# A change to a kernel

A Trainium2 kernel in raw Bass. Each change is traced through the code before it is run; then its result is given, and at the end why.

## The inputs

From the reference program:

~~~python
D_MODEL = 1024
BATCH = 1
SEQ = 256
DEPTH = 2
MEM_LEN = 256
MIX_WIDTH = D_MODEL
HG_WIDTH = MIX_WIDTH // 2
HG_HEADS = 4
HG_DK = HG_WIDTH // HG_HEADS
HG_DV = HG_WIDTH // HG_HEADS
HG_CHUNK = 64
ATT_WIDTH = MIX_WIDTH - HG_WIDTH
ATT_HEADS = 8
ATT_DH = ATT_WIDTH // ATT_HEADS
DILATED_PATTERNS = ((128, 1), (512, 4), (2048, 16))
ROPE_THETA = 10000.0
X_HEADS = 4
X_DH = D_MODEL // X_HEADS
N_GROUPS = 4
EXPERTS_PER_GROUP = 4
N_EXPERTS = N_GROUPS * EXPERTS_PER_GROUP
TOP_K_IN_GROUP = 2
EXPERT_FF = 512
NORM_EPS = 1e-6
IN_PROJ_WIDTH = 4 * HG_WIDTH + 3 * ATT_WIDTH
IN_SPLITS = (HG_WIDTH, 2 * HG_WIDTH, 3 * HG_WIDTH, 4 * HG_WIDTH,
             4 * HG_WIDTH + ATT_WIDTH, 4 * HG_WIDTH + 2 * ATT_WIDTH)
kernel_name = 'hybrid_hgrn2_dilated_attn_hmoe'
F32 = jnp.float32
_drawn_inputs = setup_inputs
def setup_inputs(seed: int = 0) -> dict:
    key = jax.random.key(seed)
    ks = jax.random.split(key, 24)
    def w(k, shape, fan_in):
        return jax.random.normal(k, shape, F32) * (fan_in ** -0.5)
    def gain(k, shape):
        return 1.0 + 0.02 * jax.random.normal(k, shape, F32)
    return {
        'x': jax.random.normal(ks[0], (BATCH, SEQ, D_MODEL), F32),
        'mem': jax.random.normal(ks[1], (BATCH, MEM_LEN, D_MODEL), F32),
        'positions': (jnp.arange(SEQ, dtype=jnp.int32)[None, :]
                      + jax.random.randint(ks[2], (BATCH, 1), 0, 4096, dtype=jnp.int32)),
        'norm_mix': gain(ks[3], (DEPTH, D_MODEL)),
        'w_in': w(ks[4], (DEPTH, D_MODEL, IN_PROJ_WIDTH), D_MODEL),
        'hg_lower_bounds': 1.0 + 0.1 * jax.random.normal(ks[5], (DEPTH, HG_WIDTH), F32),
        'hg_out_norm': gain(ks[6], (DEPTH, HG_WIDTH)),
        'w_out': w(ks[7], (DEPTH, MIX_WIDTH, D_MODEL), MIX_WIDTH),
        'norm_cross': gain(ks[8], (DEPTH, D_MODEL)),
        'norm_mem': gain(ks[9], (DEPTH, D_MODEL)),
        'wq_x': w(ks[10], (DEPTH, D_MODEL, D_MODEL), D_MODEL),
        'wkv_x': w(ks[11], (DEPTH, D_MODEL, 2 * D_MODEL), D_MODEL),
        'wo_x': w(ks[12], (DEPTH, D_MODEL, D_MODEL), D_MODEL),
        'norm_ffn': gain(ks[13], (DEPTH, D_MODEL)),
        'w_router_group': w(ks[14], (DEPTH, D_MODEL, N_GROUPS), D_MODEL),
        'w_router_expert': w(ks[15], (DEPTH, D_MODEL, N_EXPERTS), D_MODEL),
        'w_gate': w(ks[16], (DEPTH, N_EXPERTS, D_MODEL, EXPERT_FF), D_MODEL),
        'w_up': w(ks[17], (DEPTH, N_EXPERTS, D_MODEL, EXPERT_FF), D_MODEL),
        'w_down': w(ks[18], (DEPTH, N_EXPERTS, EXPERT_FF, D_MODEL), EXPERT_FF),
        'norm_final': gain(ks[19], (D_MODEL,)),
    }
def setup_inputs(seed=0):
    import zlib
    import numpy as np
    out = dict(_drawn_inputs(seed))
    spreads = {}
    factors = {'norm_cross': 4.041, 'norm_mem': 3.051, 'norm_final': 2.844}
    for name, (base, spread) in spreads.items():
        noise = np.random.default_rng([zlib.crc32(name.encode()), seed]).standard_normal(out[name].shape)
        drawn = base * np.exp(spread * noise) if base else spread * noise
        out[name] = __import__('jax').numpy.asarray(drawn.astype(out[name].dtype))
    for name, factor in factors.items():
        out[name] = (out[name] * factor).astype(out[name].dtype)
    return out
~~~

## The kernel

This version passes the check below. Parts that the changes do not touch are left out, as marked.

~~~python
import math
from contextlib import ExitStack
import numpy as np
import concourse.bass as bass
from concourse import mybir
P = 128
ALU = mybir.AluOpType
ACT = mybir.ActivationFunctionType
F32 = mybir.dt.float32
I32 = mybir.dt.int32
BF16 = mybir.dt.bfloat16
AX = mybir.AxisListType.X
D = 1024
C = D // P
T = 256
M = T // P
DEPTH = 2
HG_HEADS = 4
ATT_HEADS = 8
DH = 64
X_HEADS = 4
X_DH = D // X_HEADS
N_GROUPS = 4
N_EXPERTS = 16
FF = 512
W = 512
NEG = -1.0e30
EPS = 1e-6
ROPE_THETA = 10000.0
SLOTS = 7
LATE, KEYS, WORK = SLOTS, SLOTS + 1, SLOTS + 2
MORE_SLOTS = [{4: WORK}, {0: LATE, 5: KEYS, 6: WORK}]
UNITS = ["k0", "k1", "v0", "v1", "hf", "hq", "hi", "av", "hg", "aq", "ak", "o0", "o1", "q0", "q1", "p0", "p1"]
SUMS, Q_SUMS, P_SUMS = "sums", "qsums", "psums"
ALL_SUMS = (SUMS, Q_SUMS, P_SUMS)
# ... lines 36 to 41 stand in the diff
           [("aq0", "D")], [("aq1", "D")], [("ak0", "D")], [("ak1", "D")]]
def job_list():
    quarters = [(m, c) for m in range(M) for c in range(2)]
    jobs = [(f"t1_{m}{c}", "D") for m, c in quarters]
    jobs += [(f"{name}{k}", "A") for name in ("hf", "hq") for k in range(2)]
    jobs += FIRST_SEVENTHS
    for j, some in enumerate(BETWEEN):
        jobs += some + [(f"lev{j}_{m}", "D") for m in range(M)]
    jobs += [("m4", "D")] + [(f"{name}{m}", "A") for name in ("qT", "kT") for m in range(M)]
    jobs += [("cross", "D")]
    jobs += [(f"hp{m}", "D") for m in range(M)]
    jobs += [(f"s{k}", "D") for k in range(6)] + [(f"t2_{m}", "A") for m in range(M)]
    jobs += [(f"et{k}", "DA"[k % 2]) for k in range(6)]
    jobs += [("ap0", "D"), ("ap1", "A")]
    jobs += [(f"wo{n}{m}", "D") for m in range(M) for n in range(2)]
    jobs += [("t3_00", "D"), ("t3_01", "D"), ("q_1", "A"), ("t3_10", "D"), ("t3_11", "D"), ("q_2", "D"), ("q_6", "A"), ("q_5", "A"), ("q_7", "D"), ("q_3", "D"), ("sx01", "A"), ("sx00", "A"),
             ("q_4", "A"), ("sx10", "A"), ("sx11", "A")]
    jobs += [(f"pt0{jb}", "D") for jb in range(2)] + [("px0", "D"), ("px1", "A")]
    jobs += [(f"pt1{jb}", "D") for jb in range(2)] + [("p_1", "D"), ("px2", "D"), ("px3", "A")]
    jobs += [(f"p_{i}", "D") for i in (7, 6, 5, 4)]
    jobs += [("t5_00", "D"), ("t5_01", "D"), ("p_2", "D"), ("rt0", "D"), ("rank0", "D"), ("p_3", "D"), ("t5_10", "D"), ("t5_11", "D"), ("rt1", "D")]
    return jobs + [("rank", "D")]
JOBS = job_list()
NAMES = [n for n, _ in JOBS]
NJ = len(JOBS)
EMPTIER = dict(JOBS)
NTH = {n: sum(w == EMPTIER[n] for _, w in JOBS[:i + 1]) for i, (n, _) in enumerate(JOBS)}
EMPTIED = {w: sum(x == w for _, x in JOBS) for w in "AD"}
# ... lines 70 to 72 left out
def bank_plan(more):
    bank_of, before, free, begun = {}, {}, [(i % 8, None) for i in range(1, 9)], set()
# ... lines 75 to 77 left out
    for name in NAMES + more:
# ... lines 79 to 81 left out
        if name in more:
            free.sort(key=lambda bank: bank[0] in FIRST_ROWS)
        if name in ONTO:
            bank_of[name], before[name] = bank_of[ONTO[name]], ONTO[name]
        elif name not in begun:
# ... lines 87 to 94 left out
def unit_places():
    order = []
    for layer in range(DEPTH):
# ... lines 98 to 104 left out
        order += [(layer, key, more.get(j % n)) for j, key in enumerate(EXPERT_UNITS)]
    places, at, tenants = {}, 0, {}
    for layer, key, slot in order:
        if slot in ALL_SUMS:
            slot = places[layer, slot][0]
        elif slot is None:
            slot, at = at % SLOTS, at + 1
        had = tenants.setdefault(slot, [])
        places[layer, key] = slot, sum(k not in ALL_SUMS for _, k in had) + 1, had[-1] if had else None
        had.append((layer, key))
    return places
PLACES = unit_places()
# ... lines 117 to 132 left out
def routed_counts(layer):
    names = [(0, "first0"), (0, "first1"), (0, "half")]
    for p in range(PAIRS):
# ... lines 136 to 139 left out
        rows = [(p, "rows0"), (p, "rows1")] if p + 1 < PAIRS else []
        names += (rows + acts if rows_first(layer, p) else acts + rows) + [(p, "weights"), (p, "down0"), (p, "down1")]
        if not put_off(layer, p):
            names += [(p, f"out{n}{m}") for n, m in out_order(p)]
    return {name: i + 1 for i, name in enumerate(names)}
# ... lines 145 to 153 left out
def trunk(nc, x_in, mem_in, pos_in, inv_in, gains_in, og_in, w_mix, w_router, w_experts, nf_in, out):
    ctx = ExitStack()
    with ctx:
# ... lines 157 to 162 left out
        xs = sb("xs", [P, M, D])
# ... lines 164 to 171 left out
        work = sb("work", [P, 4, HG_HEADS * T])
        S = late[:, 2 * M * W:3 * M * W].rearrange("p (m a t) -> p m a t", m=M, a=HG_HEADS)
        PT = sb("PT", [P, 3, ATT_HEADS, P])
        S01 = PT[:, 2, 0:HG_HEADS, :]
# ... lines 176 to 178 left out
        lev = sb("lev", [P, 8, P])
# ... lines 180 to 191 left out
        before = sb("before", [P, P], BF16)
        ones = sb("ones", [P, P], BF16)
        chosen = sb("chosen", [P, M, N_EXPERTS], BF16)
        Q = work[:, 0, :].rearrange("p (a t) -> p a t", a=HG_HEADS)
        K = work[:, 1, :].rearrange("p (a t) -> p a t", a=HG_HEADS)
        F = work[:, 2, :].rearrange("p (a t) -> p a t", a=HG_HEADS)
        TOT = work[:, 3, :].rearrange("p (a t) -> p a t", a=HG_HEADS)
# ... lines 199 to 219 left out
        banks = [ctx.enter_context(nc.psum_tensor(f"bank{i}", [P, W], F32)) for i in range(8)]
        loaded = [[sem(f"loaded{s}_{half}") for half in range(2)] for s in range(SLOTS + 3)]
        last_loaded = [[sem(f"last_loaded{s}_{c}") for c in range(4)] for s in range(2, 6)]
# ... lines 223 to 246 left out
        q_done = sem("q_done")
        k_done = sem("k_done")
# ... lines 249 to 286 left out
        r_sent = per_layer("r_sent")
        r_loaded = [[sem(f"r_loaded{l}_{q}") for q in range(2)] for l in range(DEPTH)]
        dve_chain, pool_chain, act_chain = sem("dve_chain"), sem("pool_chain"), sem("act_chain")
        fin_done, out_done = sem("fin_done"), sem("out_done")
        def bank(name):
            return banks[BANK[name]]
# ... lines 293 to 296 left out
            eng.wait_ge(empt[who], L * EMPTIED[who] + NTH[name])
        def slot_view(slot):
            if slot < SLOTS:
                return ring[:, slot, :]
            return {LATE: late[:, :], KEYS: keys[:, :, :, :].rearrange("p a c t -> p (a c t)"), WORK: E}[slot]
        def unit(name, L=0):
            return slot_view(PLACES[L, name][0]).rearrange("p (c n) -> p c n", c=C)
        def wait_loaded(eng, L, key, half):
            slot, nth, _ = PLACES[L, key]
            eng.wait_ge(loaded[slot][half], 16 * nth)
        def wait_free(eng, L, key, half=1):
            slot, _, had = PLACES[L, key]
            if had is None or slot >= SLOTS and had[0] != L:
                if slot >= SLOTS:
                    wait_job(eng, L, {LATE: "ap1", KEYS: "sx11", WORK: "pt11"}[slot])
                return
            l, old = had
            if isinstance(old, tuple):
                first = (3 * PAIRS + 1) * l + 1
                eng.wait_ge(slots_read, first + (0 if half == 0 and old in ((0, 0), (0, 1)) else 3 * old[0] + old[1] // 2 + 1))
            elif old in UNITS[:KV_UNITS]:
# ... lines 318 to 323 stand in the diff
        final_gain = lev[:, :, :].rearrange("p a t -> p (a t)")
        router = og[:, 0:C * (N_GROUPS + N_EXPERTS)].rearrange("p (c n) -> p c n", c=C)
        kv_unit = late[:, 0:C * W].rearrange("p (c n) -> p c n", c=C)
        tots = []
        off = 0
        for j in range(1, 7):
            tots.append(TOT[:, :, off:off + (T >> j)])
            off += T >> j
        def token_sums(i):
            return xs[:, :, :].rearrange("p m (i c t) -> p (m i) c t", c=4, t=P)[:, i, :, :]
        def rows_block(m, k):
            return hT[:, 4 * k:4 * k + 4, m * P:(m + 1) * P]
        def weight_block(L, name, k):
            return unit(name, L)[:, 4 * k:4 * k + 4, :]
        def q_block(L, m, n):
            return QxT[:, 4 * n:4 * n + 4, m * P:(m + 1) * P]
        def q_found(name):
            return bank(name)[:, :].rearrange("p (n t) -> p n t", t=P)
        def last(L):
            return L == DEPTH - 1
        spare_of = [Vx if last(L) else xs for L in range(DEPTH)]
# ... lines 345 to 362 left out
        sloti = wsm[:, 220:224].bitcast(I32)
        base16 = wsm[:, 224:240]
        mostf = wsm[:, 240:241]
        most = wsm[:, 241:242].bitcast(I32)
# ... lines 367 to 374 left out
        rows = [rot[:, 0:D], rot[:, D:2 * D]]
# ... lines 376 to 387 left out
        def either_way(eng, L, routed, dense, routed_first=None, routed_last=None, dense_first=None, dense_last=None):
            eng.wait_ge(flag_done, L + 1)
            fullest = eng.value_load(most[0:1, 0:1], min_val=0, max_val=T)
            with eng.If(fullest > CAP):
                if dense_first:
                    dense_first()
                for p in range(PAIRS):
                    dense(p)
                if dense_last:
                    dense_last()
            with eng.Else():
                if routed_first:
                    routed_first()
                for p in range(PAIRS):
                    routed(p)
                if routed_last:
                    routed_last()
        block = ctx.enter_context(nc.Block())
        @block.sync
        def _(sp):
# ... lines 408 to 415 left out
            for L in range(DEPTH):
                for u, name in enumerate(UNITS):
                    if L == 0 and u == 2:
                        sp.dma_start(x[:, :, :], x_in.rearrange("(m p) d -> p m d", p=P)).then_inc(x_loaded, 16)
                    if L and u < KV_UNITS:
                        continue
# ... lines 422 to 426 left out
                for i, key in enumerate(EXPERT_UNITS):
                    slot, _, had = PLACES[L, key]
# ... lines 429 to 433 left out
                    elif had == (L, (0, 1)):
                        continue
                    elif last(L) and key[0] >= PAIRS // 2:
                        if key[1] % 2:
                            continue
# ... lines 439 to 445 left out
                        else:
                            for c in range(4):
                                for each in two:
                                    part = slice(c * D, (c + 1) * D)
# ... lines 450 to 454 left out
        def _(pe):
# ... lines 456 to 458 left out
            def open_bank(L, name):
                if BANK_BEFORE[name]:
                    wait_emptied(pe, L, BANK_BEFORE[name])
                else:
                    pe.wait_ge(kv_emptied, BANK[name] + 1 if L == 0 else 8 * L + (8 if BANK[name] == 0 else LOOP_KV))
                return banks[BANK[name]]
            def close(ins):
                ins.then_inc(job_done, 1)
            def transposes(L, name, src, rows=P):
                b = open_bank(L, name)
                for k, s in enumerate(src):
                    last = nc.tensor.transpose(b[:, k * P:(k + 1) * P], s, ident[:, :])
                close(last)
            def by_columns(src, m, c2):
                return [src[:, m, (4 * c2 + k) * P:(4 * c2 + k + 1) * P] for k in range(4)]
            def project(L, name, lhs, m, w):
                b = open_bank(L, name)
                for c in range(C):
                    last = nc.tensor.matmul(b[:, :], lhs[:, c, m * P:(m + 1) * P], w[:, c, :], start=(c == 0), stop=(c == C - 1))
                close(last)
            def project_T(L, name, rhs, w, n2, halves=()):
                b = open_bank(L, name)
# ... lines 481 to 486 left out
                close(last)
# ... lines 488 to 508 left out
            for _ in range(14):
                nc.tensor.matmul(banks[0][:, 0:P], ident[:, :], ident[:, :], start=True, stop=True)
            memrow = E[:, 0:M * D].rearrange("p (m d) -> p m d", m=M)
            for m in range(M):
                pe.wait_ge(mem_scaled, m + 1)
                for c2 in range(2):
                    b = banks[4 + 2 * m + c2]
                    for k, s in enumerate(by_columns(memrow, m, c2)):
# ... lines 517 to 519 left out
            def layers_from(L, sums_read=None):
# ... lines 521 to 545 left out
                def seventh(name):
# ... lines 547 to 550 left out
                        "m4": (rows_block(1, 1), 0, weight_block(L, "hi", 0), 7)}[name]
                    if name in ("m1", "m2"):
                        wait_loaded(pe, L, "hi", int(name[1]) - 1)
                    if name == "m3":
                        wait_unit(L, "av")
                    if sums_at:
                        pe.wait_ge(token_sum, 4 * L + sums_at)
                    if weights_at:
                        pe.wait_ge(weight_sum, 7 * L + weights_at)
                    b = open_bank(L, name)
                    for c in range(4):
                        last = nc.tensor.matmul(b[:, :], rows_at[:, c, :], weights[:, c, :], start=(c == 0), stop=(c == 3))
                    close(last)
                for name, _ in FIRST_SEVENTHS:
                    seventh(name)
                for j, some in enumerate(BETWEEN):
                    for name, _ in some:
                        if name[0] == "m":
                            seventh(name)
                        else:
                            rows_by(name)
# ... lines 572 to 577 stand in the diff
                        if j >= 2:
# ... lines 579 to 586 stand in the diff
                    for m in range(M):
                        pe.wait_ge(rot_done, 4 * L + 2 * w + m + 1)
                        rr = rot[:, (2 * w + m) * W:(2 * w + m + 1) * W]
                        transposes(L, f"{name}{m}", [rr[:, k * P:(k + 1) * P] for k in range(4)])
                pe.wait_ge(q_done, 16 * L + 16)
                pe.wait_ge(k_done, 14 * L + 14)
                b = open_bank(L, "cross")
                for a in range(HG_HEADS):
                    last = nc.tensor.matmul(b[:, a * P:(a + 1) * P], K[:, a, 0:P], Q[:, a, P:T], start=True, stop=True)
                close(last)
                wait_emptied(pe, L, "lev7_1")
                wait_emptied(pe, L, "m4")
                for m in range(M):
                    if m:
                        wait_emptied(pe, L, "cross")
                    b = open_bank(L, f"hp{m}")
                    for a in range(HG_HEADS):
                        o = b[:, a * P:(a + 1) * P]
                        last = nc.tensor.matmul(o, S[:, m, a, :], hi[:, m, a * P:(a + 1) * P], start=True, stop=(m == 0))
                        if m:
                            last = nc.tensor.matmul(o, S01[:, a, :], hi[:, 0, a * P:(a + 1) * P], start=False, stop=True)
                    close(last)
                def two_scores(k):
                    m, even = SCORES[k]
                    n = (m + 1) * P
                    held_banks = [open_bank(L, f"s{k + u}") for u in range(2)]
                    for i, h in enumerate(even):
                        g = h // 2
                        for u, b in enumerate(held_banks):
                            last = nc.tensor.matmul(b[:, i * n:(i + 1) * n], attT[64 * u:64 * u + 64, g, m * P:(m + 1) * P],
                                                    attT[64 * u:64 * u + 64, 4 + g, 0:n], start=True, stop=True)
                            if i + 1 == len(even):
                                close(last)
# ... lines 620 to 630 left out
                def values(g):
                    b = open_bank(L, f"ap{g}")
# ... lines 633 to 641 left out
                    close(last)
# ... lines 643 to 648 left out
                def first_half(name, n, m):
                    if m == 0:
                        wait_unit(L, f"{name[0]}{n}")
                    held[name[1:], n, m] = open_bank(L, f"{name[1:]}{n}{m}")
# ... lines 653 to 672 left out
                for i, (n, m) in enumerate(outputs):
                    if i == 0:
# ... lines 675 to 677 left out
                        close(rows_out("owo", n, m, range(6, C)))
                    else:
                        close(rows_out("owo", n, m, range(4, C)))
                def q_seventh(name):
# ... lines 682 to 693 left out
                    b = open_bank(L, name)
# ... lines 695 to 698 left out
                    close(last)
# ... lines 700 to 706 left out
                def memory_scores(g, m, ready):
                    wait_emptied(pe, L, ready)
                    b = open_bank(L, f"sx{g}{m}")
# ... lines 710 to 714 left out
                    close(last)
# ... lines 716 to 719 left out
                def memory_values(g):
                    wait_emptied(pe, L, f"pt{g}1")
                    for h in (2 * g, 2 * g + 1):
                        b = open_bank(L, f"px{h}")
# ... lines 724 to 728 left out
                        close(last)
# ... lines 730 to 737 left out
                def p_seventh(name, chunks=range(4)):
# ... lines 739 to 751 left out
                    b = open_bank(L, name) if chunks[0] == 0 else bank(name)
# ... lines 753 to 755 left out
                    if chunks[-1] == 3:
                        close(last)
# ... lines 758 to 762 left out
                def logits(m):
                    if m == 0:
                        pe.wait_ge(router_loaded, 16 * (L + 1))
                    b = open_bank(L, f"rt{m}")
# ... lines 767 to 770 left out
                    close(last)
# ... lines 772 to 782 left out
                b = open_bank(L, "rank0")
                close(nc.tensor.matmul(b[:, 0:NE], before[:, :], chosen[:, 0, :], start=True, stop=True))
# ... lines 785 to 813 left out
                b = open_bank(L, "rank")
                nc.tensor.matmul(b[:, 0:NE], before[:, :], chosen[:, 1, :], start=True, stop=True)
                nc.tensor.matmul(b[:, NE:2 * NE], ones[:, :], chosen[:, 0, :], start=True, stop=False)
                close(nc.tensor.matmul(b[:, NE:2 * NE], ones[:, :], chosen[:, 1, :], start=False, stop=True))
# ... lines 818 to 821 left out
                def fill(p, s, quarters=range(4)):
                    for q in quarters:
                        if L + 1 == DEPTH and p + 1 == PAIRS and s >= 2:
                            pe.wait_ge(last_loaded[s - 2][q], 16)
                        elif q % 2 == 0:
# ... lines 827 to 854 left out
                def rows_transposes(p, c2):
# ... lines 856 to 859 left out
                    for k in range(4):
                        last = nc.tensor.transpose(banks[c2][:, k * P:(k + 1) * P], rows[p % 2][:, (4 * c2 + k) * P:(4 * c2 + k + 1) * P], ident[:, :])
# ... lines 862 to 903 left out
                def routed(p):
# ... lines 905 to 915 left out
                def dense(p):
# ... lines 917 to 944 left out
                with pe.If(fullest <= CAP):
                    for p in range(PAIRS):
                        routed(p)
                    if L + 1 < DEPTH:
                        layers_from(L + 1, lambda: pe.wait_ge(r_added[L], 4 * PAIRS + 4))
                with pe.Else():
                    if L + 1 < DEPTH:
                        pe.wait_ge(kv_emptied, 8 + ROUTER_KV)
                    for p in range(PAIRS):
                        dense(p)
# ... lines 955 to 961 left out
        def _(act):
# ... lines 963 to 976 left out
            with nc.allow_non_contiguous_dma(reason="small vectors, once"):
                act.dma_start(early[:, 0:M].bitcast(I32), pos_in.rearrange("(m p) -> p m", p=P)).then_inc(angles_loaded, 16)
# ... lines 979 to 982 left out
            act.dma_start(by_slot.rearrange("(g p) d -> p g d", p=P), S[:, :, :, :].rearrange("p m a t -> p (m a t)").unsqueeze(1).to_broadcast([P, PAIRS, D]))\
# ... lines 984 to 1001 left out
            for L in range(DEPTH):
# ... lines 1003 to 1005 left out
                def empty(name, dst, func=ACT.Copy, scale=1.0, view=None):
                    wait_job(act, L, name)
                    src = bank(name)[:, :] if view is None else view
                    nc.scalar.activation(dst, src, func, scale=scale).then_inc(empt["A"], 1)
                def halves(name):
                    return bank(name)[:, :].rearrange("p (a t) -> p a t", a=2)
# ... lines 1012 to 1034 left out
                for k in range(2):
                    empty(f"hq{k}", Q[:, 2 * k:2 * k + 2, :], view=halves(f"hq{k}"))
                wait_job(act, L, "m1")
                nc.scalar.activation(hi[:, 1, :], bank("m1")[:, :], ACT.Copy)
                empty("m1", hi[:, 0, :])
                for m in range(M):
                    wait_job(act, L, f"hg{m}")
                    nc.scalar.activation(gg[:, m, :], bank(f"hg{m}")[:, :], ACT.Exp, scale=-1.0).then_inc(gate_exp, 1)
                for w, name in enumerate(("qT", "kT")):
                    for m in range(M):
                        empty(f"{name}{m}", attT[:, 4 * w:4 * w + 4, m * P:(m + 1) * P], scale=(DH ** -0.5 if w == 0 else 1.0),
                              view=bank(f"{name}{m}")[:, :].rearrange("p (g t) -> p g t", t=P))
                for m in range(M):
                    wait_job(act, L, f"hp{m}")
                    nc.scalar.activation(rot[:, m * W:(m + 1) * W], bank(f"hp{m}")[:, :], ACT.Square).then_inc(hsq_done, 1)
                for m in range(M):
                    empty(f"t2_{m}", hT[:, 0:4, m * P:(m + 1) * P], view=bank(f"t2_{m}")[:, :].rearrange("p (c t) -> p c t", c=4))
                act.dma_start(og[:, 0:C * (N_GROUPS + N_EXPERTS)], w_router[L, :, :]).then_inc(router_loaded, 16)
                at = 0
                for k, (m, heads) in enumerate(SCORES):
# ... lines 1055 to 1061 left out
                for k in (1, 3, 5):
                    empty(f"et{k}", shares_to(k), view=bank(f"et{k}")[:, :].rearrange("p (h t) -> p h t", t=P))
                empty("ap1", hT[:, 6:8, :], view=halves("ap1"))
# ... lines 1065 to 1071 left out
                for name, m, n in (("q_1", 0, 1), ("q_6", 0, 0), ("q_5", 1, 0)):
                    empty(name, q_block(L, m, n), view=q_found(name))
                for k, (g, m) in enumerate(SX_ORDER):
                    if k == 2:
                        empty("q_4", q_block(L, 1, 1), view=q_found("q_4"))
                    act.wait_ge(xmax_done, 4 * L + k + 1)
                    for i in range(2):
                        h = 2 * g + i
                        last = nc.scalar.activation(Px[:, m, h, :], bank(f"sx{g}{m}")[:, i * T:(i + 1) * T], ACT.Exp,
                                                    bias=xmx[:, m, h:h + 1], scale=X_DH ** -0.5, accum_out=xden[:, m, h:h + 1])
                    last.then_inc(empt["A"], 1)
                for h in (1, 3):
                    empty(f"px{h}", hT[:, 2 * h:2 * h + 2, :], view=halves(f"px{h}"))
                squares(6 * L + 4, ("p_4", "p_3"))
                act.wait_ge(lmax_done, 2 * L + 1)
                for m in range(M):
                    last = nc.scalar.activation(lexp[:, m, :], pad8[:, m, 0:N_GROUPS], ACT.Exp, bias=ngmx[:, m:m + 1],
                                                scale=rstd[:, m:m + 1], accum_out=gsum[:, m:m + 1])
                last.then_inc(lexp_done, 1)
                act.wait_ge(lmax_done, 2 * L + 2)
                for m in range(M):
                    last = nc.scalar.activation(e2[:, m:m + 1], e2[:, m:m + 1], ACT.Exp, scale=rstd[:, m:m + 1])
                last.then_inc(lexp_done, 1)
                if L + 1 < DEPTH:
                    for i in range(ROUTER_KV):
# ... lines 1097 to 1106 stand in the diff
                def routed(p):
# ... lines 1108 to 1114 stand in the diff
                        nc.scalar.activation(ractT_of[L][:, 2 * half:2 * half + 2, :], banks[ACT_BANK[half]][:, 0:2 * P].rearrange("p (c t) -> p c t", c=2),
                                             ACT.Copy).then_inc(r_evac[L], 1)
                    act.wait_ge(r_jobs[L], ROUTED[L][p, "weights"])
                    nc.scalar.activation(gatedT, banks[7][:, 0:M * P].rearrange("p (m t) -> p m t", m=M), ACT.Copy).then_inc(r_evac[L], 1)
                    if p + 3 < PAIRS:
                        load_rows(p + 3)
                    for n in range(2):
                        act.wait_ge(r_jobs[L], ROUTED[L][p, f"down{n}"])
                        nc.scalar.activation(yrows[:, n * W:(n + 1) * W], banks[5 + n][:, :], ACT.Copy).then_inc(r_evac[L], 1)
                    act.sem_inc(slots_read, 1)
                    if L + 1 < DEPTH and ROUTER_KV + p < LOOP_KV:
                        next_kv(ROUTER_KV + p, banks[0])
                def dense(p):
                    n4 = 4 * p + 4
                    for b2 in range(2):
                        for m in range(M):
                            act.wait_ge(d_jobs[L], DENSE_JOBS * p + 10 * b2 + m + 1)
                            act.wait_ge(d_act[L], n4 + 2 * b2)
                            nc.scalar.activation(gexp_of[L][:, m, :], banks[m][:, :], ACT.Exp, scale=minus_rstd[:, m:m + 1]).then_inc(d_gexp[L], 1)
                        for m in range(M):
                            act.wait_ge(d_jobs[L], DENSE_JOBS * p + 10 * b2 + 4 + 3 * m + 1)
                            nc.scalar.activation(actT[:, :, :], banks[4][:, :].rearrange("p (c t) -> p c t", c=4), ACT.Copy)\
                              .then_inc(d_actT[L], 1)
                def dense_last():
# ... lines 1139 to 1145 stand in the diff
                    act.wait_ge(fin_done, 2 * m + n + 1)
                    act.dma_start(out[m * P:(m + 1) * P, n * W:(n + 1) * W], xs[:, m, n * W:(n + 1) * W]).then_inc(out_done, 16)
            act.wait_ge(out_done, 16 * 2 * M)
        @block.gpsimd
        def _(pool):
            chain = Chain(pool, pool_chain)
            link = chain.link
            nc.gpsimd.memset(sm[:, :], 0.0).then_inc(zeroed, 1)
            pool.wait_ge(zeroed, 1)
            nc.gpsimd.iota(PT[:, 0, 0, :].bitcast(I32), pattern=[[1, P]], base=P, channel_multiplier=-1)
            nc.gpsimd.iota(PT[:, 1, 0, :].bitcast(I32), pattern=[[1, P]], base=0, channel_multiplier=0)
            nc.gpsimd.iota(PT[:, 1, 1, :].bitcast(I32), pattern=[[0, P]], base=0, channel_multiplier=1).then_inc(iota_done, 1)
            nc.gpsimd.iota(io16, pattern=[[1, N_EXPERTS]], base=0, channel_multiplier=0, allow_small_or_imprecise_dtypes=True)\
              .then_inc(iota_done, 1)
            nc.gpsimd.iota(columns[:, :], pattern=[[1, P]], base=0, channel_multiplier=0, allow_small_or_imprecise_dtypes=True)
            link(nc.gpsimd.memset(expo, -0.5))
            nc.gpsimd.memset(ident[:, :], 0.0).then_inc(ident_done, 1)
            pool.wait_ge(ident_done, 1)
            nc.gpsimd.affine_select(out=ident[:, :], in_=ident[:, :], compare_op=ALU.not_equal, fill=1.0, base=0,
                                    pattern=[[-1, P]], channel_multiplier=1).then_inc(ident_done, 1)
            nc.gpsimd.memset(pad8[:, :, :], NEG)
            nc.gpsimd.memset(S[:, :, :, :], 0.0).then_inc(zeroed, 1)
# ... lines 1168 to 1177 left out
            for l in range(1, DEPTH):
                nc.gpsimd.tensor_tensor(memT[:, :, :], memT[:, :, :], gains[:, l, 16:24].unsqueeze(2).to_broadcast([P, C, T]), ALU.mult)\
                  .then_inc(memg_done, 1)
            for L in range(DEPTH):
# ... lines 1182 to 1188 left out
                if L:
                    pool.wait_ge(kv_done, 8 * L + 8)
                    nc.gpsimd.memset(S[:, :, :, :], 0.0).then_inc(late_reset, 1)
# ... lines 1192 to 1213 left out
                for j in range(7):
                    h = 1 << j
                    tj = [F] + tots
                    for m in range(M):
                        kv = K[:, :, m * P:(m + 1) * P].rearrange("p a (b u i) -> p a b u i", u=2, i=h)[:, :, :, 0, :]
                        tv = tj[j][:, :, m * (P // h):(m + 1) * (P // h)].rearrange("p a (b u) -> p a b u", u=2)[:, :, :, 1]
                        wait_job(pool, L, f"lev{j + 1}_{m}")
                        nc.gpsimd.tensor_tensor(kv, kv, tv.unsqueeze(3).to_broadcast([P, HG_HEADS, P // (2 * h), h]), ALU.mult)\
                          .then_inc(k_done, 1)
                        pool.wait_ge(k_done, 14 * L + 2 * j + m + 1)
# ... lines 1224 to 1226 left out
                for m in range(M):
                    pool.wait_ge(hms_done, 2 * L + m + 1)
                    root(hrs[:, m, :], hss[:, m, :], P, HG_HEADS).then_inc(hrs_done, 1)
# ... lines 1230 to 1233 left out
                with pool.If(fullest <= CAP):
                    pool.wait_ge(rows_zeroed, 16)
                    pool.wait_ge(r_slots[L], 1)
                    for m in range(M):
                        for k in range(2):
                            nc.gpsimd.indirect_dma_start(out=by_slot, out_offset=bass.IndirectOffsetOnAxis(ap=sloti[:, 2 * m + k:2 * m + k + 1], axis=0),
                                                         in_=xs[:, m, :], in_offset=None).then_inc(r_sent[L], 16)
# ... lines 1241 to 1245 left out
        def _(dve):
# ... lines 1247 to 1258 left out
            for m in range(M):
                for c2 in range(2):
                    dve.wait_ge(mem_tr, 2 * m + c2 + 1)
                    V.tensor_tensor(hT[:, 4 * c2:4 * c2 + 4, m * P:(m + 1) * P],
                                    banks[4 + 2 * m + c2][:, :].rearrange("p (c t) -> p c t", c=4),
                                    gains[:, 0, 16 + 4 * c2:20 + 4 * c2].unsqueeze(2).to_broadcast([P, 4, P]), ALU.mult)\
# ... lines 1265 to 1272 left out
            link(V.tensor_copy(posf, early[:, 0:M].bitcast(I32)))
# ... lines 1274 to 1297 left out
            dif, fi, pi = (PT[:, 0, 0, :].bitcast(I32), PT[:, 1, 0, :].bitcast(I32), PT[:, 1, 1, :].bitcast(I32))
            tmp = PT[:, 2, 0, :].bitcast(I32)
# ... lines 1300 to 1322 left out
            V.tensor_scalar(lev[:, 0, :], dif, float(P), None, ALU.is_equal)
            for j in range(7):
                link(V.tensor_scalar(tmp, fi, j, None, ALU.logical_shift_right))
                link(V.tensor_scalar(lev[:, j + 1, :], tmp, 1.0, None, ALU.is_equal))
                link(V.tensor_tensor(lev[:, j + 1, :], lev[:, j + 1, :], ge, ALU.mult))
# ... lines 1328 to 1343 left out
            for L in range(DEPTH):
                def emptied(ins):
                    ins.then_inc(empt["D"], 1)
                def rows_T(t, m, g0):
                    for c2 in range(2):
                        wait_job(dve, L, f"{t}_{m}{c2}")
                        emptied(V.tensor_tensor(hT[:, 4 * c2:4 * c2 + 4, m * P:(m + 1) * P],
                                                bank(f"{t}_{m}{c2}")[:, :].rearrange("p (c t) -> p c t", c=4),
                                                gains[:, L, g0 + 4 * c2:g0 + 4 * c2 + 4].unsqueeze(2).to_broadcast([P, 4, P]), ALU.mult))
# ... lines 1353 to 1357 left out
                for i, (one, two, op) in enumerate(((rows_block(1, 0), rows_block(1, 1), ALU.add), (token_sums(0), rows_block(0, 0), ALU.subtract),
# ... lines 1359 to 1361 left out
                def add_seventh(name, dst, src, ready):
                    wait_emptied(dve, L, ready)
                    wait_job(dve, L, name)
                    return V.tensor_tensor(dst, bank(name)[:, :], src, ALU.add)
# ... lines 1366 to 1369 left out
                for a in range(HG_HEADS):
# ... lines 1371 to 1373 left out
                V.tensor_scalar(K[:, :, :].rearrange("p a t -> p (a t)"), Fall, -1.0, 1.0, ALU.mult, ALU.add).then_inc(f_done, 1)
                dve.wait_ge(og_loaded, 16 * L + 16)
                def rotate(w, m):
                    name = f"{('aq', 'ak')[w]}{m}"
                    wait_job(dve, L, name)
                    t = bank(name)[:, :].rearrange("p (h u i) -> p h u i", u=2, i=32)
                    r = rot[:, (2 * w + m) * W:(2 * w + m + 1) * W].rearrange("p (h u i) -> p h u i", u=2, i=32)
                    b = PT[:, 0, 0:4, :].rearrange("p a (h u i) -> p (a h) u i", u=2, i=32)
                    cs = cosT[:, m, :].unsqueeze(1).unsqueeze(1).to_broadcast([P, ATT_HEADS, 2, 32])
                    sn = sinT[:, m, :].unsqueeze(1).unsqueeze(1).to_broadcast([P, ATT_HEADS, 2, 32])
                    V.tensor_tensor(r, t, cs, ALU.mult)
                    emptied(V.tensor_tensor(b, t, sn, ALU.mult))
# ... lines 1386 to 1388 left out
                def gate(m):
# ... lines 1390 to 1393 left out
                    link(V.tensor_tensor(g, bank(f"hg{m}")[:, :], g, ALU.mult))
                    emptied(V.tensor_tensor(g, g, og[:, :], ALU.mult))
                dve.wait_ge(tot_done, 6 * L + 6)
                tj = [F] + tots
                emptied(add_seventh("m2", hi[:, 0, :], hi[:, 0, :], "m1"))
                for j, some in enumerate(BETWEEN):
                    name = some[0][0]
                    if name[:2] in ("aq", "ak"):
                        rotate(("aq", "ak").index(name[:2]), int(name[2]))
                    elif name[:2] == "hg":
                        gate(int(name[2]))
                    elif name == "m6":
                        emptied(add_seventh("m6", hi[:, 1, :], hi[:, 1, :], "m1"))
                        emptied(add_seventh("m5", av[:, 0, :], hi[:, 1, :], "m6"))
                    elif name == "m7":
                        add_seventh("m7", av[:, 1, :], av[:, 0, :], "m5")
                        emptied(add_seventh("m7", hi[:, 1, :], hi[:, 1, :], "m6"))
                        emptied(add_seventh("m3", av[:, 0, :], av[:, 0, :], "m7"))
                    if L == 0 and j == 0:
                        dve.wait_ge(rows_zeroed, 16)
                    if L and j == 0:
# ... lines 1415 to 1422 stand in the diff
                        else:
                            h = 1 << (j - 1)
                            qv = Qm.rearrange("p a (b u i) -> p a b u i", u=2, i=h)[:, :, :, 1, :]
                            tv = tj[j - 1][:, :, m * (P // h):(m + 1) * (P // h)].rearrange("p a (b u) -> p a b u", u=2)[:, :, :, 0]
                            V.tensor_tensor(qv, qv, tv.unsqueeze(3).to_broadcast([P, HG_HEADS, P // (2 * h), h]), ALU.mult)\
                             .then_inc(q_done, 1)
                        dve.wait_ge(q_done, 16 * L + 2 * j + m + 1)
                emptied(add_seventh("m4", hi[:, 1, :], hi[:, 1, :], "m7"))
                wait_job(dve, L, "cross")
                emptied(V.tensor_copy(S01[:, :, :], bank("cross")[:, :].rearrange("p (a t) -> p a t", t=P)))
                for m in range(M):
                    dve.wait_ge(hsq_done, 2 * L + m + 1)
                    V.tensor_reduce(hss[:, m, :], rot[:, m * W:(m + 1) * W].rearrange("p (h v) -> p h v", v=P), AX, ALU.add).then_inc(hms_done, 1)
                    emptied(V.tensor_tensor(gg[:, m, :], bank(f"hp{m}")[:, :], gg[:, m, :], ALU.mult))
                for m in range(M):
                    wait_emptied(dve, L, f"hp{m}")
                    dve.wait_ge(hrs_done, 2 * L + m + 1)
                    yh = gg[:, m, :].rearrange("p (h v) -> p h v", v=P)
                    V.tensor_tensor(yh, yh, hrs[:, m, :].unsqueeze(2).to_broadcast([P, HG_HEADS, P]), ALU.mult).then_inc(y_done, 1)
                def score_part(k):
                    m, heads = SCORES[k]
                    n, nh, h0 = (m + 1) * P, len(heads), heads[0]
                    eh = E[:, m * D:m * D + ATT_HEADS * n].rearrange("p (g u n) -> p g u n", u=2, n=n)
                    at = sum(len(heads) for _, heads in SCORES[:k])
                    return eh[:, h0 // 2:h0 // 2 + nh, h0 % 2, :], at, n, nh
                def score_max(k):
                    wait_job(dve, L, f"s{k}")
                    e, at, n, nh = score_part(k)
                    src = bank(f"s{k}")[:, :].rearrange("p (g n) -> p g n", n=n)
                    if SCORES[k][0]:
                        V.tensor_tensor(e[:, :, 0:P], src[:, :, 0:P], bias10[:, :].unsqueeze(1).to_broadcast([P, nh, P]), ALU.add)
                    last = V.tensor_tensor(e[:, :, n - P:n], src[:, :, n - P:n], bias0[:, :].unsqueeze(1).to_broadcast([P, nh, P]), ALU.add)
                    emptied(last)
                    wait_emptied(dve, L, f"s{k}")
                    V.tensor_reduce(nmx[:, at:at + nh], e, AX, ALU.max, negate=True).then_inc(max_done, 1)
                def score_share(k):
# ... lines 1459 to 1462 left out
                    V.tensor_tensor(e, e, rd.unsqueeze(2).to_broadcast([P, nh, n]), ALU.mult).then_inc(shares_done, 1)
                dve.wait_ge(k_done, 14 * L + 14)
# ... lines 1465 to 1470 left out
                for k in (0, 2, 4):
                    wait_job(dve, L, f"et{k}")
                    emptied(V.tensor_copy(shares_to(k), bank(f"et{k}")[:, :].rearrange("p (h t) -> p h t", t=P)))
                wait_job(dve, L, "ap0")
                emptied(V.tensor_copy(hT[:, 4:6, :], bank("ap0")[:, :].rearrange("p (a t) -> p a t", t=T)))
# ... lines 1476 to 1491 left out
                def add_out(n, m):
                    wait_job(dve, L, f"wo{n}{m}")
                    xv = x[:, m, n * W:(n + 1) * W]
                    emptied(V.tensor_tensor(xv, bank(f"wo{n}{m}")[:, :], xv, ALU.add))
# ... lines 1496 to 1517 left out
                def q_sum(name, m, n, ready):
                    wait_emptied(dve, L, ready)
                    wait_job(dve, L, name)
                    emptied(V.tensor_tensor(q_block(L, m, n), q_found(name), q_block(L, m, n), ALU.add))
# ... lines 1522 to 1532 left out
                def memory_max(g, m):
                    wait_job(dve, L, f"sx{g}{m}")
                    mv = xmx[:, m, 2 * g:2 * g + 2]
                    link(V.tensor_reduce(mv, bank(f"sx{g}{m}")[:, :].rearrange("p (h s) -> p h s", s=T), AX, ALU.max, negate=True))
                    V.tensor_scalar(mv, mv, X_DH ** -0.5, None, ALU.mult).then_inc(xmax_done, 1)
                def memory_share(g, m):
# ... lines 1539 to 1542 left out
                    V.tensor_tensor(px, px, rd.unsqueeze(2).to_broadcast([P, 2, T]), ALU.mult).then_inc(px_scaled, 1)
                def memory_kept(g):
                    for jb in range(2):
                        wait_job(dve, L, f"pt{g}{jb}")
                        emptied(V.tensor_copy(PTx[:, jb, 2 * g:2 * g + 2, :, :],
                                              bank(f"pt{g}{jb}")[:, :].rearrange("p (h m t) -> p h m t", h=2, t=P)))
                def values_kept(h):
                    wait_job(dve, L, f"px{h}")
                    emptied(V.tensor_copy(hT[:, 2 * h:2 * h + 2, :], bank(f"px{h}")[:, :].rearrange("p (a t) -> p a t", t=T)))
# ... lines 1552 to 1565 left out
                def p_sum(name, *parts):
                    wait_job(dve, L, name)
                    for m, n in parts:
                        xv = x[:, m, n * W:(n + 1) * W]
                        last = V.tensor_tensor(xv, bank(name)[:, :], xv, ALU.add)
                    emptied(last)
# ... lines 1572 to 1584 left out
                def choose(m):
                    wait_job(dve, L, f"rt{m}")
                    found = bank(f"rt{m}")[:, 0:N_GROUPS + N_EXPERTS]
                    link(V.tensor_copy(pad8[:, m, 0:N_GROUPS], found[:, 0:N_GROUPS]))
# ... lines 1589 to 1593 left out
                    emptied(V.tensor_tensor(elog[:, m, :].rearrange("p (g e) -> p g e", e=4),
                                            found[:, N_GROUPS:].rearrange("p (g e) -> p g e", e=4),
                                            oneg[:, m, :].unsqueeze(2).to_broadcast([P, N_GROUPS, 4]), ALU.add))
# ... lines 1597 to 1600 left out
                    link(V.tensor_tensor(one2[:, m, :, :], io16.unsqueeze(1).to_broadcast([P, 2, N_EXPERTS]),
                                         idxf[:, m, 0:2].unsqueeze(2).to_broadcast([P, 2, N_EXPERTS]), ALU.is_equal))
# ... lines 1603 to 1609 left out
                emptied(V.tensor_tensor(rank[:, 0, :], base16, bank("rank0")[:, 0:N_EXPERTS], ALU.add))
                p_sum("p_3", (1, 1))
                def slots(m):
                    link(V.tensor_tensor(pick[:, m, :, :], one2[:, m, :, :], rank[:, m, :].unsqueeze(1).to_broadcast([P, 2, N_EXPERTS]), ALU.mult))
# ... lines 1614 to 1626 left out
                V.tensor_tensor(e2.unsqueeze(2), top8[:, :, 1:2], top8[:, :, 0:1], ALU.subtract).then_inc(lmax_done, 1)
                wait_job(dve, L, "rank")
                bk = bank("rank")
                V.tensor_reduce(mostf, bk[:, N_EXPERTS:2 * N_EXPERTS], AX, ALU.max)
                emptied(V.tensor_tensor(rank[:, 1, :], top16, bk[:, 0:N_EXPERTS], ALU.subtract))
# ... lines 1632 to 1642 left out
                def rows_transposed(p, c2, job):
                    dve.wait_ge(r_jobs[L], job)
                    V.tensor_tensor(rows_T_of(p)[:, 4 * c2:4 * c2 + 4, :], banks[c2][:, :].rearrange("p (c t) -> p c t", c=4),
                                    gains[:, L, 24 + 4 * c2:28 + 4 * c2].unsqueeze(2).to_broadcast([P, 4, P]), ALU.mult).then_inc(r_rowsT[L], 1)
# ... lines 1647 to 1659 left out
                def routed(p):
# ... lines 1661 to 1675 left out
                    for half in range(2):
                        part = slice(half * W // 2, (half + 1) * W // 2)
# ... lines 1678 to 1680 left out
                    if p + 1 < PAIRS:
                        for c2 in range(2):
                            rows_transposed(p + 1, c2, ROUTED[L][p, f"rows{c2}"])
# ... lines 1684 to 1693 left out
                def dense(p):
# ... lines 1695 to 1720 left out
                either_way(dve, L, routed, dense, None, None, gates_of_all, all_added)
            dve.wait_ge(nf_loaded, 16)
            for m in range(M):
                dve.wait_ge(rstd_done, 6 * DEPTH + m + 1)
                for n in range(2):
                    part = slice(n * W, (n + 1) * W)
# ... lines 1727 to 1738 left out
def kernel(**inputs):
# ... lines 1740 to 1748 left out
    bounds = a.pop("hg_lower_bounds").reshape(DEPTH, HG_HEADS, P).transpose(2, 0, 1)
# ... lines 1750 to 1761 left out
~~~

## The check

Each version is built for the chip and then run in the instruction-level simulator with its race detector on. The run must end, and the outputs must be finite and agree with the reference within bounds. A version can fail by a data race, a semaphore race, a deadlock, NaN or inf, wrong values, a read of memory that it has not written, or a refusal by the build. The simulator fills memory that was never written with NaN and refuses most reads of bytes that still belong to an earlier tile.

## Change 1, to the kernel above

~~~diff
--- before.py
+++ after.py
@@ -36,6 +36,7 @@
 SAME_SLOT = {P_SUMS: Q_SUMS}
 SUMS_AFTER = {"av": SUMS, "q1": Q_SUMS, "p1": P_SUMS}
 KV_UNITS = 4
+TOP, HALF, QUARTER = 7, P // 2, P // 4
 PAIRS = N_EXPERTS // 2
 FIRST_SEVENTHS = [("m1", "A"), ("m2", "D")]
 BETWEEN = [[("m6", "D"), ("m5", "D")], [("m7", "D"), ("m3", "D")], [("hg0", "D")], [("hg1", "D")],
@@ -318,6 +319,9 @@
                 eng.wait_ge(kv_done, 2 * UNITS.index(old) + 2)
             else:
                 wait_job(eng, l, LAST_USE[old])
+        def later(view, j):
+            h = 1 << (j - 1)
+            return view.rearrange("p (b u i) -> p b u i", u=2, i=h)[:, :, 1, :]
         def shares_to(k):
             h0 = 4 * (k if k < 2 else k // 4)
             return PT1[:, h0:h0 + 4, :] if k in (3, 5) else PT0[:, h0:h0 + 4, 0 if k < 2 else 1, :]
@@ -572,6 +576,17 @@
                     if j == 0:
                         pe.wait_ge(f_done, 2 * L + 2)
                         wait_emptied(pe, L, "hq1")
+                    if j == TOP:
+                        pe.wait_ge(q_done, 16 * L + 2 * j)
+                        pe.wait_ge(k_done, 14 * L + 2 * (j - 1))
+                        tops = [open_bank(L, f"lev{j}_{m}") for m in range(M)]
+                        for a in range(HG_HEADS):
+                            for m, b in enumerate(tops):
+                                last = nc.tensor.matmul(b[HALF * m:HALF * (m + 1), a * HALF:(a + 1) * HALF], K[:, a, m * P:m * P + HALF],
+                                                        Q[:, a, m * P + HALF:(m + 1) * P], start=True, stop=True)
+                                if a + 1 == HG_HEADS:
+                                    close(last)
+                        continue
                     for m in range(M):
                         if j >= 1:
                             pe.wait_ge(q_done, 16 * L + 2 * (j - 1) + m + 1)
@@ -579,8 +594,13 @@
                             pe.wait_ge(k_done, 14 * L + 2 * (j - 2) + m + 1)
                         b = open_bank(L, f"lev{j}_{m}")
                         for a in range(HG_HEADS):
-                            last = nc.tensor.matmul(b[:, a * P:(a + 1) * P], K[:, a, m * P:(m + 1) * P],
-                                                    Q[:, a, m * P:(m + 1) * P], start=True, stop=True)
+                            for i in range(2):
+                                if j:
+                                    last = nc.tensor.matmul(b[HALF * i:HALF * (i + 1), a * QUARTER:(a + 1) * QUARTER], K[:, a, m * P + HALF * i:m * P + HALF * (i + 1)],
+                                                            later(Q[:, a, m * P + HALF * i:m * P + HALF * (i + 1)], j), start=True, stop=True)
+                            if j == 0:
+                                last = nc.tensor.matmul(b[:, a * P:(a + 1) * P], K[:, a, m * P:(m + 1) * P],
+                                                        Q[:, a, m * P:(m + 1) * P], start=True, stop=True)
                         close(last)
                 seventh("m4")
                 for w, name in enumerate(("qT", "kT")):
@@ -1097,10 +1117,6 @@
                         next_kv(i, banks[BANK[f"router_kv{i}"]])
                 def load_rows(p):
                     act.dma_start(rows[p % 2], by_slot[p * P:(p + 1) * P, :]).then_inc(r_loaded[L][p % 2], 16)
-                def first_loads():
-                    act.wait_ge(r_sent[L], 16 * 2 * M)
-                    for p in (1, 2):
-                        load_rows(p)
                 def units_read(p, name):
                     act.wait_ge(r_jobs[L], ROUTED[L][p, name])
                     act.sem_inc(slots_read, 1)
@@ -1108,7 +1124,12 @@
                     if p == 0:
                         units_read(p, "half")
                     units_read(p, "gate")
+                    if p == 0:
+                        act.wait_ge(r_sent[L], 16 * 2 * M)
                     nc.scalar.activation(rexp_of[L], banks[2][:, :], ACT.Exp, scale=-1.0).then_inc(r_gexp[L], 1)
+                    if p == 0:
+                        for q in (1, 2):
+                            load_rows(q)
                     units_read(p, "up")
                     for half in range(2):
                         act.wait_ge(r_jobs[L], ROUTED[L][p, f"act{half}"])
@@ -1139,7 +1160,7 @@
                     if L + 1 < DEPTH:
                         for j in range(ROUTER_KV, LOOP_KV):
                             next_kv(j, banks[j])
-                either_way(act, L, routed, dense, first_loads, None, None, dense_last)
+                either_way(act, L, routed, dense, None, None, None, dense_last)
             squares_of_sums(DEPTH - 1)
             for m in range(M):
                 for n in range(2):
@@ -1415,8 +1436,20 @@
                         dve.wait_ge(late_reset, L)
                     for m in range(M):
                         wait_job(dve, L, f"lev{j}_{m}")
-                        emptied(V.copy_predicated(S[:, m, :, :], lev[:, j, :].bitcast(I32).unsqueeze(1).to_broadcast([P, HG_HEADS, P]),
-                                                  bank(f"lev{j}_{m}")[:, :].rearrange("p (a t) -> p a t", t=P)))
+                        found = bank(f"lev{j}_{m}")
+                        if j == TOP:
+                            emptied(V.tensor_copy(S[0:HALF, m, :, HALF:P], found[HALF * m:HALF * (m + 1), 0:HG_HEADS * HALF].rearrange("p (a t) -> p a t", t=HALF)))
+                        elif j:
+                            h = 1 << (j - 1)
+                            for i in range(2):
+                                rows, cols = slice(HALF * i, HALF * (i + 1)), slice(HALF * i, HALF * (i + 1))
+                                into = S[rows, m, :, cols].rearrange("p a (b u i) -> p a b u i", u=2, i=h)[:, :, :, 1, :]
+                                mask = later(lev[rows, j, cols], j).bitcast(I32).unsqueeze(1).to_broadcast([HALF, HG_HEADS, QUARTER // h, h])
+                                copied = V.copy_predicated(into, mask, found[rows, 0:HG_HEADS * QUARTER].rearrange("p (a b i) -> p a b i", a=HG_HEADS, i=h))
+                            emptied(copied)
+                        else:
+                            emptied(V.copy_predicated(S[:, m, :, :], lev[:, j, :].bitcast(I32).unsqueeze(1).to_broadcast([P, HG_HEADS, P]),
+                                                      found[:, :].rearrange("p (a t) -> p a t", t=P)))
                         Qm = Q[:, :, m * P:(m + 1) * P]
                         if j == 0:
                             V.tensor_tensor(Qm, Qm, F[:, :, m * P:(m + 1) * P], ALU.mult).then_inc(q_done, 1)
~~~

### Trace

1. Hunks in order.
- Constants `TOP, HALF, QUARTER` = 7, 64, 32.
- Helper `later(view, j)`: the second half of each 2h block, h = 2^(j-1).
- PE, j == 7: both `lev7_*` banks are opened together and filled with 64x64 products. Waits are on `q_done` and `k_done`.
- PE, j = 1..6: two 64-row products per head, 32 columns each. j = 0 is unchanged.
- ACT: `first_loads` is removed. Its `r_sent` wait and the loads of rows 1 and 2 move into `routed(0)`, around the `rexp_of` activation.
- DVE: evacuation into `S` has three forms. New locals are `found`, `rows`, `cols`, `into`, `mask`, `copied`.

2. Do `TOP`'s waits cover its operands? The old waits for j = 7 were `16*L + 2*6 + m + 1` and `14*L + 2*5 + m + 1`. With m = 1 these are 16L+14 and 14L+12. The new ones are `16 * L + 2 * j` = 16L+14 and `14 * L + 2 * (j - 1)` = 14L+12, so they match the m = 1 case and cover m = 0. Can they be reached before any `lev7` job? `q_done` 16L+14 comes from DVE at j = 6, m = 1, which waits on `lev6_1`. `k_done` 14L+12 comes from Pool loop index 5, m = 1, which also waits on `lev6_1`. Both depend only on a job already closed, so no cycle forms.

3. Both banks are opened before either closes. This would hang only if the tenant before `lev7_1` were `lev7_0`, or a job emptied after it. The bank assignment body is left out. The plan starts with eight entries, and `lev7_0` is still unread when `lev7_1` gets its bank. Even `ak1` as former tenant is safe, because DVE runs `rotate` for j = 7 before it waits on `lev7_0`. The printed lines show no cycle.

4. Close order at TOP: for a = 0..3 the m = 0 matmul precedes the m = 1 one. At a = 3, `lev7_0` closes and then `lev7_1`, which is the `JOBS` order. The TensorE page says matmuls complete in program order, so `job_done` keeps its meaning. After `lev7_0`, Pool rewrites K's m = 0 part and DVE rewrites Q's m = 0 part. The matmul still outstanding reads `K[:, a, P:P + HALF]` and `Q[:, a, P + HALF:2 * P]`, which are m = 1 only. The overlap is disjoint.

5. Is the arithmetic right at TOP? Mask `lev[:, 7, :]` comes from `fi >> 6 == 1` times `ge`. `fi` is finished in left-out lines, but the level structure of the Pool and DVE multiplies (`u` = 0 for K, `u` = 1 for Q) makes the pair set s in 0..63, t in 64..127. The matmul uses exactly those columns. DVE copies `found[64m:64m+64, 0:256]` into `S[0:HALF, m, :, HALF:P]`, a full unmasked block, shape [64, 4, 64] on both sides. For m = 1 the input starts at partition 64 and the output at 0. It is one PSUM input and both starts are quadrant boundaries, so the two-input rule does not arise. Every element read was written: rows 64m to 64m+63, columns a*64 to a*64+63.

6. Middle levels. Take j = 1: h = 1, `later` on 64 columns gives [128, 32, 1], 32 moving columns. Output is `b[64i:64i+64, 32a:32a+32]`. j = 3: h = 4, giving [128, 8, 4]. j = 6: h = 32, giving [128, 1, 32]. Blocks 2h are at most 64, so no wanted pair crosses halves, and i = 0, 1 cover the diagonal squares. The dropped off-diagonal squares hold no mask ones for j up to 6.
The destination takes [64, 4, 32/h, h] from `S[rows, m, :, cols]`, the mask gives the same shape through `later(lev[rows, j, cols], j)`, and the source column is a*32 + b*h + i. That equals the order in which the moving operand was streamed. Unwanted K rows with u = 1 are masked off.

7. Are these operands legal? Stationary is [128, 64] and the output starts at partition 0 or 64, which the TensorE page allows as a column tile. Output [64, 32] is two-dimensional while the moving view has two free dims. The free counts agree at 32, but the builder's shape check is not printed. `copy_predicated` has three free dims per operand, as does the existing `V.tensor_tensor(qv, qv, tv...)`. Mask, PSUM source and destination share start partition 64i, so no quadrant mismatch arises. The bitcast keeps 4-byte elements.

8. PSUM flags: each product uses `start=True, stop=True`. The PSUM page says the clear covers the bank across the written quadrants, bits only. Nothing in these banks accumulates, so i = 0 in quadrants 0 and 1 and i = 1 in 2 and 3 keep their data. The two column tiles may be in the bank together, and they use the same full row tile, so the row-tile collision does not apply.

9. Release of the bank: for j = 1..6 only the second `copy_predicated` increments `empt["D"]`, so the count per job remains one. The two writes to `S` are disjoint in partitions. DVE is a FIFO, so the increment of the second follows the first's reads. The next level's writes touch different elements: TOP writes the upper-right square, earlier levels the diagonal ones. Within the diagonal squares each level has its own `into` columns shared with other levels, but writes are predicated. A possible read-modify of unselected bytes would be separated by the DVE self-wait `dve.wait_ge(q_done, 16 * L + 2 * j + m + 1)`, attached after the evacuation. `hp0` still waits `wait_emptied(pe, L, "lev7_1")`.

10. ACT move. What did `first_loads` protect? The `r_sent` wait held back every ACT write that might land in `xs`, since `spare_of` is `xs` for L = 0 while the scatter reads `xs[:, m, :]`. The wait now sits before the `rexp_of` write, the first ACT write of `routed(0)`. DVE writes that follow `r_gexp` inherit it. Only `units_read` increments of `slots_read` now run earlier. They release weight slots (ring, late, keys, E), whose readers are covered by `r_jobs`, not `xs`.

11. Can the later loads deadlock? PE needs rows 1 for `(0, "rows0")`. In `routed_counts` rows come after the elements of lines 136 to 139, which are left out but must include gate and up. The loads need job `gate` and the scatters only, so PE is not awaited in a circle. Row 2 goes to `rows[0]` as before, only later, and `load_rows(p + 3)` at p = 0 still follows on the same queue. `r_loaded` counts: slot 1 gets row 1 then 3, slot 0 gets row 2 then 4, the same sequence.

12. Name capture: `rows, cols = slice(...)` sits directly in the DVE block function, which makes `rows` local there and hides the list `rows = [rot[:, 0:D], rot[:, D:2 * D]]`. Any `rows[...]` in DVE code would break the build. Printed DVE code has no `rows[...]`, only names such as `rows_T`, `rows_block`, `rows_T_of` and `rows_transposed`. PE and ACT use the list in their own functions. Lines 1647 to 1659 and 1661 to 1675 are left out. The routed exponent uses `scale=-1.0`, which suggests rows are scaled before the scatter, leaving DVE no reason to read the loaded list.
On PE, `i` and `last` are reused in `layers_from`, where `last` was already assigned.

13. Weighing. Waits, shapes, coverage and ordering agree on the printed lines. The riskiest new access is the TOP copy of m = 1 from PSUM partitions 64..127 to `S[0:64]`. It is closed by the matmul writing `b[HALF * m:HALF * (m + 1), ...]` and the unchanged `wait_job`. Residual risk is a builder check on shapes, or a left-out DVE use of `rows`. The forecast is a pass.

Verdict before the run: it passes the check (chance of passing: 80 in 100).

### Result

The version passed the check. It also gave the right result on a Trainium2 chip.

## Why change 1 passed

A near version failed with a data race:

~~~text
RaceCondition: Single-core race (core 0)
WRITE(xs) without proper synchronization with prior op READ(xs) that updates r_sent0 to 64, but this WRITE only waited on r_sent0 >= 0. The prior op is SDMA packets on SWDGE queue 0 (qPoolDynamic) engines 0,1,2,3,4,5,6,7,8,9,10,11,12,13,14,15 (#3 on engine 0).
Prior Instruction I-10381 :  PL DMACopy out=[dt.float32@by_slot_set:[[1024, 1024], [1, 1024]]] in=[dt.float32@xs_set+1024:[[2048, 128], [1, 1024]], dt.int32@wsm_set+223:[[258, 128], [1, 1]], R[Pool_last_index_10379]] queue=qPoolDynamic mode=Copy oob_is_err=True cce_op=AluOpType.bypass single_packet=False ant_dge_precooked=False  update:S[r_sent0]+=16
[cut]
~~~

From that version to this one:

~~~diff
--- before.py
+++ after.py
@@ -1125,7 +1125,8 @@
                         units_read(p, "half")
                     units_read(p, "gate")
+                    if p == 0:
+                        act.wait_ge(r_sent[L], 16 * 2 * M)
                     nc.scalar.activation(rexp_of[L], banks[2][:, :], ACT.Exp, scale=-1.0).then_inc(r_gexp[L], 1)
                     if p == 0:
-                        act.wait_ge(r_sent[L], 16 * 2 * M)
                         for q in (1, 2):
                             load_rows(q)
~~~

The change could most easily have broken when `first_loads` was removed. For `L` = 0, Pool's `indirect_dma_start` calls read `xs[:, m, :]` through `in_=`, and `spare_of` names `xs` as spare space. A routed write there must therefore follow the scatters. There are 2*M = 4 of them at 16 each, so `act.wait_ge(r_sent[L], 16 * 2 * M)` waits for 64. In this version it stands before the activation that writes `rexp_of[L]` and increments `r_gexp[L]`.

The near version had the wait after that activation. Its message reports `WRITE(xs)` against a `READ(xs)` that "updates r_sent0 to 64", where the write "only waited on r_sent0 >= 0". The prior op is a Pool `DMACopy` reading `xs_set+1024`, the row for m = 1. The writer is cut; it is likely this activation, whose destination is defined in a left-out line.

The `gate` job wait does not order the write, because it follows PE's work and not the scatters. The message reports the missing wait, and the DMA page of the Trainium skill gives the rule behind it: only the full semaphore count says that a DMA's data has landed, so only then is its source surely read. In the kernel before the change, `first_loads` ran that wait before any `routed(p)`.

The narrower level products also hold: at `TOP` the waits are 16L+14 and 14L+12, the old m = 1 values.

The trace in hindsight. Step 10 decided it: it named the `xs` read by the scatter and the wait ahead of the `rexp_of` write. 

Step 3 rested on the left-out body of `bank_plan`, step 10 on left-out DVE lines for "inherit it", step 11 on lines 136 to 139, and step 12 on a guess from `scale=-1.0`. The pass settles the builder's shape check of step 7 and the doubt about `rows` in step 12. The chip's right result supports the `TOP` copy from partitions 64..127 to 0..63.

To carry over. When a semaphore wait is moved out of a prologue into a loop body, list every write it used to precede, including writes into a buffer reused as scratch while a DMA still reads it, and check that the new place precedes the first of them.
